# A change to a kernel

A Trainium2 kernel in raw Bass. Each change is traced through the code before it is run; then its result is given, and at the end why.

## The inputs

From the reference program:

~~~python
D_MODEL = 1024
BATCH = 1
SEQ = 512
DEPTH = 1
DEC_BATCH = 8
DEC_SEQ = 16
PAST_LEN = 1024
CHUNK = 64
GLA_BLOCK = 16
EPS = 1e-6
SSD_HEADS = 16
SSD_HEAD_DIM = 64
SSD_INNER = SSD_HEADS * SSD_HEAD_DIM
SSD_GROUPS = 2
SSD_STATE = 128
SSD_CONV = 4
SSD_CONV_DIM = SSD_INNER + 2 * SSD_GROUPS * SSD_STATE
GLA_HEADS = 4
GLA_DK = 128
GLA_DV = 256
GLA_RANK = 16
GLA_TAU = 16.0
ML_HEADS = 4
ML_DK = 256
ML_DV = 256
ML_INNER = ML_HEADS * ML_DV
FFN_HIDDEN = -(-8 * D_MODEL // (3 * 256)) * 256
IN_SPLITS = (SSD_INNER, SSD_CONV_DIM, SSD_HEADS,
             GLA_HEADS * GLA_DK, GLA_HEADS * GLA_DK, GLA_HEADS * GLA_DV,
             GLA_HEADS * GLA_DV, GLA_RANK,
             ML_HEADS * ML_DK, ML_HEADS * ML_DK, ML_INNER,
             ML_HEADS, ML_HEADS, ML_INNER,
             3 * D_MODEL)
IN_DIM = sum(IN_SPLITS)
kernel_name = 'gated_parallel_ssd_gla_mlstm_stream_step'
~~~

The reference program's inputs, by name, type and shape:

~~~text
x_prompt: float32 [1, 512, 1024]
x_sample: float32 [8, 16, 1024]
c_prompt: float32 [1, 1024]
c_sample: float32 [8, 1024]
state_ssd_conv: float32 [1, 8, 3, 1536]
state_ssd: float32 [1, 8, 16, 64, 128]
state_gla: float32 [1, 8, 4, 128, 256]
state_mlstm_c: float32 [1, 8, 4, 256, 256]
state_mlstm_n: float32 [1, 8, 4, 256]
state_mlstm_m: float32 [1, 8, 4]
w_ada: float32 [1, 1024, 6144]
b_ada: float32 [1, 6144]
g_pre_mix: float32 [1, 1024]
g_post_mix: float32 [1, 1024]
g_pre_ffn: float32 [1, 1024]
g_post_ffn: float32 [1, 1024]
w_in: float32 [1, 1024, 12840]
ssd_conv_w: float32 [1, 4, 1536]
ssd_conv_b: float32 [1, 1536]
ssd_dt_bias: float32 [1, 16]
ssd_a_log: float32 [1, 16]
ssd_d: float32 [1, 16]
ssd_norm: float32 [1, 1024]
gla_w_gate: float32 [1, 16, 512]
gla_b_gate: float32 [1, 512]
gla_norm: float32 [1, 1024]
ml_b_i: float32 [1, 4]
ml_b_f: float32 [1, 4]
ml_b_o: float32 [1, 1024]
ml_norm: float32 [1, 1024]
b_branch: float32 [1, 3072]
w_br_ssd: float32 [1, 1024, 1024]
w_br_gla: float32 [1, 1024, 1024]
w_br_ml: float32 [1, 1024, 1024]
w_out: float32 [1, 1024, 1024]
w_ffn_gate: float32 [1, 1024, 2816]
w_ffn_up: float32 [1, 1024, 2816]
w_ffn_down: float32 [1, 2816, 1024]
~~~

## The kernel

This version passes the check below. Parts that the changes do not touch are left out, as marked.

~~~python
from contextlib import ExitStack
import numpy as np
import concourse.bass as bass
from concourse import mybir
F32 = mybir.dt.float32
F32R = mybir.dt.float32r
BF16 = mybir.dt.bfloat16
ALU = mybir.AluOpType
ACT = mybir.ActivationFunctionType
AX = mybir.AxisListType.X
P = 128
D = 1024
KT = D // P
SEQ, DEC_B, DEC_S = 512, 8, 16
T = SEQ + DEC_B * DEC_S
NT = T // P
NPT = SEQ // P
HALF = T // 2
NSTREAM = 1 + DEC_B
# ... lines 20 to 27 left out
CB = 512
# ... lines 29 to 54 left out
        same = seg[:, None] == seg[None, :]
# ... lines 56 to 78 left out
    def sem(self, name):
        if name not in self.sems:
            self.sems[name] = self.stack.enter_context(self.nc.semaphore(self.tag + name))
        return self.sems[name]
# ... lines 83 to 97 left out
def over(ap, axis, n):
    ap = ap.unsqueeze(axis)
    shape = list(ap.shape)
    shape[axis] = n
    return ap.to_broadcast(shape)
def rows_of(ap, n):
    return ap.partition_broadcast(n)
ADA_FIRST = 2 * D // CB
ADA_ALL = 6 * D // CB
QUADS = 4
QW = QUADS * CB
def ada_product(nc, acc, c_t, w, k):
    for j in range(QUADS):
        last = nc.tensor.matmul(acc[j * 32:(j + 1) * 32, :], c_t[:, k, :], w[:, j * CB:(j + 1) * CB],
                                start=(k == 0), stop=(k == KT - 1))
    return last
# ... lines 114 to 119 left out
        self.nc, self.stack, self.tag, self.all, self.shared, self.own = nc, stack, tag, sems, shared, {}
        self.single = single
    def sem(self, name):
        if self.shared is None or name in self.single:
            return self.all.sem(self.tag + name)
        if name not in self.own:
            self.own[name] = self.shared.take()
        return self.own[name]
# ... lines 128 to 137 left out
class Stage:
    PREV = ()
# ... lines 140 to 143 left out
    def end(self, eng):
        eng.drain().then_inc(self.m.sem("finished"), 1)
CW = 256
WINO_BANK = (0, 1, 4, 2, 3, 0, 3)
class Chunk:
    def __init__(self, kind, how, pieces, dst=0, units=None):
        self.kind, self.how, self.pieces, self.dst = kind, how, pieces, dst
        self.n_units = units or (4 if kind == "CM" else NT)
class Projection:
# ... lines 153 to 158 stand in the diff
        E = m.sem
        self.raw = m.sb("raw", [P, 2, KT, CW])
        self.hi = m.sb("hi", [P, 2, KT, CW], F32R)
        self.lo = m.sb("lo", [P, 2, KT, CW], F32R)
        self.acc = m.ps("acc", [P, 2, 512])
        self.tm_out = m.sb("tm_out", [P, self.RING, CW])
        self.cm_out = m.sb("cm_out", [P, self.RING, HALF])
# ... lines 166 to 171 stand in the diff
        self.tabulate()
    def how(self, u):
        return self.chunks[self.units[u][0]].how
    def tabulate(self):
        U, N = len(self.units), len(self.chunks)
        self.first, self.final = [None] * N, [None] * N
        self.ring, self.nth, self.bank, self.rank = [], [], [], []
        seen, tm, cm, used = {}, 0, 0, [0] * 8
        for u, (n, x) in enumerate(self.units):
# ... lines 181 to 183 left out
            self.nth.append(seen.get(how, 0))
            seen[how] = self.nth[-1] + 1
# ... lines 186 to 194 stand in the diff
        u_out = self.first[self.first_of("out")]
        self.blocks, self.free_at, held, at = {}, {}, [None] * 8, None
        for n, c in enumerate(self.chunks):
# ... lines 198 to 240 left out
        self.index = {job: k for k, job in enumerate([(0, 0), (0, 1)] + [job for sp in self.splits for job in sp])}
# ... lines 242 to 245 left out
    def buffers(self, n):
        s = self.slot[n]
        if s >= 2:
            c = slice((s - 2) * CW, (s - 1) * CW)
            own = self.merge.yt[0]
            return self.raw_x[:, s - 2], own[0][:, :, c], own[1][:, :, c]
        return self.raw[:, s], self.hi[:, s], self.lo[:, s]
    def load(self, sp, n):
        s = self.slot[n]
        before = [k for k in range(n) if self.slot[k] == s]
# ... lines 256 to 264 left out
    def split_hi(self, act, n, q):
        if self.chunks[n].how in ("wino", "down"):
            return self.block_hi(act, n, q)
        raw, hi, _ = self.buffers(n)
# ... lines 269 to 276 left out
        self.nc.scalar.activation(hi[:, k, 0:w], raw[:, k, 0:w], ACT.Copy).then_inc(self.hi_done, 1)
    def split_lo(self, dve, n, q):
        if self.chunks[n].how in ("wino", "down"):
            return self.block_lo(dve, n, q)
        raw, hi, lo = self.buffers(n)
        w, k = self.width(n), slice(4 * q, 4 * q + 4)
        dve.wait_ge(self.hi_done, self.index[n, q] + 1)
        self.nc.vector.tensor_tensor(lo[:, k, 0:w], raw[:, k, 0:w], hi[:, k, 0:w].bitcast(F32), ALU.subtract
                                     ).then_inc(self.lo_done, 1)
# ... lines 286 to 294 left out
        own = self.blocks[n, q]
        flat = part[:].rearrange("p s k c -> p (s k c)")[:, own[0] * 512:(own[-1] + 1) * 512]
        return flat if self.chunks[n].how == "down" else flat.rearrange("p (k c) -> p k c", k=4)
    def block_hi(self, act, n, q):
# ... lines 299 to 303 left out
        self.nc.scalar.activation(self.block(self.hi, n, q), self.block_source(n, q), ACT.Copy).then_inc(self.hi_done, 1)
    def block_lo(self, dve, n, q):
        if self.chunks[n].how == "wino":
            self.ffn.sum(dve, n, q)
        dve.wait_ge(self.hi_done, self.index[n, q] + 1)
        self.nc.vector.tensor_tensor(self.block(self.lo, n, q), self.block_source(n, q),
                                     self.block(self.hi, n, q).bitcast(F32), ALU.subtract).then_inc(self.lo_done, 1)
    def out(self, u):
        b = self.bank[u]
        return self.acc[:, b] if b < 2 else self.mx[:, b - 2]
    def unit_out(self, n, x):
        return self.out(self.first[n] + x)[:, 0:HALF]
    def multiply(self, pe, u):
# ... lines 317 to 319 left out
        hi, lo = self.buffers(n)[1:] if c.how not in ("wino", "down") else (None, None)
        if c.how == "wino":
            pe.wait_ge(self.lo_done, self.index[n, x] + 1)
        elif u == self.first[n]:
            pe.wait_ge(self.lo_done, self.index[n, self.last_job[n]] + 1)
        if self.rank[u]:
            pe.wait_ge(self.read[self.bank[u]], self.rank[u])
# ... lines 327 to 330 left out
        ahi, alo = self.acts(c)
# ... lines 332 to 335 left out
        elif c.how == "up":
            self.norm.ready(pe, x)
        if c.kind == "CM":
# ... lines 339 to 347 stand in the diff
        else:
            tok = slice(x * P, (x + 1) * P)
            out = self.out(u)[:, 0:CW]
            for k in range(KT):
                nc.tensor.matmul(out, ahi[:, k, tok], lo[:, k], start=(k == 0), stop=False)
# ... lines 353 to 360 left out
    def evicted(self, eng, u):
        eng.wait_ge(self.read[self.bank[u]], self.rank[u] + 1)
    def act_unit(self, act, u):
# ... lines 364 to 369 left out
            self.act_late(act, u - 1)
        if u >= 2:
# ... lines 372 to 378 stand in the diff
            self.ring_free(act, u)
            if c.how == "copy_cm":
                nc.scalar.activation(out, acc[:, 0:HALF], ACT.Copy).then_inc(read, 1)
# ... lines 382 to 385 left out
        elif c.how in ("copy_tm", "silu_tm"):
# ... lines 387 to 389 left out
            if c.how == "copy_tm":
                nc.scalar.activation(out, acc[:, 0:CW], ACT.Copy).then_inc(read, 1)
            else:
                nc.scalar.activation(out, acc[:, 0:CW], ACT.Tanh, scale=0.5).then_inc(self.tanh_done, 1)
# ... lines 394 to 408 left out
    def act_late(self, act, u):
        how = self.how(u)
        if how == "bias_tm":
            out = self.tm_out[:, self.ring[u] % self.RING, :]
            self.evicted(act, u)
            self.nc.scalar.activation(out, out, ACT.Tanh, scale=0.5).then_inc(self.biased, 1)
# ... lines 415 to 424 left out
        if c.how in self.CM:
# ... lines 426 to 430 left out
        elif c.how in self.TM:
# ... lines 432 to 436 left out
    def dve_unit(self, dve, u):
        nc = self.nc
        n, x = self.units[u]
# ... lines 440 to 446 stand in the diff
            nc.vector.scalar_tensor_tensor(out, out, 1.0, acc[:, 0:CW], ALU.add, ALU.mult).then_inc(read, 1)
        elif c.how == "bias_tm":
# ... lines 449 to 470 left out
        if u and c.how not in ("wino", "down", "merge"):
            self.dve_late(dve, u - 1)
    def dve_late(self, dve, u):
        how = self.how(u)
# ... lines 475 to 498 left out
    def take_early(self, act, u):
        n, x = self.units[u]
        act.wait_ge(self.acc_full, u + 1)
        self.conv.take(act, self.chunks[n].dst + x // 2, x % 2, self.out(u), self.read[self.bank[u]])
    def warm_load(self, sp, n):
        self.load(sp, n)
# ... lines 505 to 513 stand in the diff
        r = self.ring[u]
        eng.wait_ge(self.cm_stored[r % self.RING], 16 * (r // self.RING + 1))
# ... lines 516 to 522 stand in the diff
        self.hi, self.lo, self.c_t, self.table, self.masks, self.table_src = *acts, c_t, table, masks, table_src
        self.c_all, self.x_rows, self.b_ada, self.mods, self.negs = c_all, x_rows, b_ada, mods, negs
        self.w_k = w_ada[0].rearrange("(k p) n -> p k n", p=P)
        self.x, self.xt = x, xt
        self.w = m.sb("w", [P, KT, QW])
        self.c_rows, self.c_silu = m.sb("c_rows", [NSTREAM, D]), m.sb("c_silu", [NSTREAM, D])
        self.junk = m.sb("junk", [P, D])
        self.bias, self.rows = m.sb("bias", [P, CB]), m.sb("rows", [P, CB])
        self.stat = m.sb("stat", [P, NT, 3])
# ... lines 532 to 539 stand in the diff
            sp.dma_start(self.c_rows[s:NSTREAM if s else 1, :], self.c_all[s]).then_inc(E("c_in"), 16)
# ... lines 541 to 553 stand in the diff
    def act_start(self, act):
        E, nc = self.m.sem, self.nc
        self.conv.load_rows(act)
        act.wait_ge(E("c_in"), 32)
        nc.scalar.activation(self.c_silu[:], self.c_rows[:], ACT.Silu).then_inc(E("silu"), 1)
        for t in range(NT + 1):
# ... lines 560 to 563 left out
            if t:
                for q in range(2):
                    act.wait_ge(E("tr"), 2 * (t - 1) + q + 1)
                    nc.scalar.activation(self.xt[:, 4 * q:4 * q + 4, (t - 1) * P:t * P],
                                         self.mx[:, 2 * ((t - 1) % 2) + q, :].rearrange("p (k c) -> p k c", k=4), ACT.Copy
# ... lines 569 to 586 stand in the diff
        nc.gpsimd.memset(self.power[:], -0.5)
        pool.drain()
        for t in range(NT):
            pool.wait_ge(E("squared"), t + 1)
# ... lines 591 to 596 stand in the diff
        nc.vector.memset(self.c_t[:], 0.0)
        dve.drain()
        dve.wait_ge(E("ct_tr"), 1)
        nc.vector.tensor_copy(self.c_t[:, :, 0:NSTREAM], self.ct_ps).then_inc(E("c_t"), 1)
        for t in range(NT):
            dve.wait_ge(E("rstd"), t + 1)
# ... lines 603 to 637 stand in the diff
        nc.vector.tensor_copy(self.masks[:, 0, :], self.ident)
        nc.vector.tensor_copy(self.masks[:, 1:, :], self.negs)
    @property
    def ct_ps(self):
        return self.proj.acc[:, 0, 0:KT * NSTREAM].rearrange("p (k s) -> p k s", k=KT)
    def pe_start(self, pe):
        E, nc = self.m.sem, self.nc
# ... lines 645 to 650 left out
        for t in range(NT):
            pe.wait_ge(E("xs"), t + 1)
            for q in range(2):
                if t >= 2:
                    pe.wait_ge(E("turned"), 2 * (t - 2) + q + 1)
                for k in range(4):
                    last = nc.tensor.transpose(self.mx[:, 2 * (t % 2) + q, k * P:(k + 1) * P],
                                               self.x[:, t, (4 * q + k) * P:(4 * q + k + 1) * P], self.ident)
                last.then_inc(E("tr"), 1)
# ... lines 660 to 682 stand in the diff
    NR = NH + 5
    STEPS = [("conv", c) for c in range(XBC // P + 2)]
    def __init__(self, nc, m, consts, mx, keep, br_rows, sources, outs, early_rows, keep_cols):
        self.nc, self.m, self.ident, self.mx = nc, m, consts("ident"), mx
        self.sources, self.outs, self.br_rows = sources, outs, br_rows
        self.x_tm, self.b_tm, self.bc_cm, self.br_bias, self.norm_cols, self.g_cols, self.pre_cols = keep
        NC, NH, NR = self.NC, self.NH, self.NR
        self.rows, self.bias_rows = early_rows[0:NR, 0:XBC], early_rows[0:8 * KT, XBC:XBC + P]
        self.cols = keep_cols
        self.raw_p = m.sb("raw_p", [P, 2, HIST + SEQ])
        self.raw_s = m.sb("raw_s", [P, 2, DEC_B, HIST + DEC_S])
        self.sums = m.sb("sums", [P, 2, T])
        self.conv = m.sb("conv", [P, 2, T])
# ... lines 696 to 698 left out
        E = m.sem
        self.rows_in, self.cols_tr, self.cols_ready = E("rows_in"), E("cols_tr"), E("cols_ready")
        self.summed, self.silu_done, self.tok_tr, self.tok_read = E("summed"), E("silu_done"), E("tok_tr"), E("tok_read")
        self.tail_read, self.taken, self.out_stored = E("tail_read"), E("taken"), E("out_stored")
    def bank(self, c):
# ... lines 704 to 713 left out
    def pe_start(self, pe):
# ... lines 715 to 718 left out
        self.nc.tensor.transpose(self.mx[:, 5, 384:384 + 8 * KT], self.bias_rows, self.ident[0:8 * KT, 0:8 * KT]
                                 ).then_inc(self.cols_tr, 1)
# ... lines 721 to 723 left out
    def dve_cols(self, dve):
        nc = self.nc
        dve.wait_ge(self.cols_tr, 1)
# ... lines 727 to 730 left out
        nc.vector.tensor_copy(self.cols[:], self.mx[:, 5, 0:self.NC * self.NR].rearrange(
            "p (c r) -> p c r", c=self.NC)).then_inc(self.cols_ready, 1)
        dve.wait_ge(self.cols_ready, 1)
    def take(self, act, c, half, acc, read):
        nc, s = self.nc, c % 2
        if half == 0:
            if c >= 2:
                act.wait_ge(self.summed, c - 1)
            nc.scalar.activation(self.raw_p[:, s, HIST:HIST + HALF], acc[:, 0:HALF], ACT.Copy).then_inc(read, 1)
# ... lines 740 to 742 left out
        nc.scalar.activation(self.raw_s[:, s, :, HIST:], acc[:, cut:HALF].rearrange("p (b t) -> p b t", b=DEC_B),
                             ACT.Copy).then_inc(read, 1)
        act.drain().then_inc(self.taken, 1)
    def dve(self, dve, step):
# ... lines 747 to 750 left out
        raw_p, raw_s, sums, tail = self.raw_p, self.raw_s, self.sums, self.tail
        col = self.cols[:, c, :]
# ... lines 753 to 783 left out
        at = self.bank(c) * 512
# ... lines 785 to 794 left out
        at = self.bank(c) * 512
# ... lines 796 to 814 left out
    def over(self, eng):
        eng.wait_ge(self.tok_read, self.NC)
        eng.wait_ge(self.out_stored, 32)
class Ssd(Stage):
# ... lines 819 to 828 left out
        self.nc, self.m, self.consts, self.masks, self.mx = nc, m, consts, masks, mx
# ... lines 830 to 836 left out
        self.xdt, self.xt, self.xd = m.sb("xdt", [P, D]), m.sb("xt", [P, D]), m.sb("xd", [P, D])
# ... lines 838 to 851 left out
        rows = lambda ap: ap.rearrange("(c a) (g j h) q n -> a g c (h q) j n", a=2, g=G, h=2)
# ... lines 853 to 859 left out
    def half(self, ap, g):
        return ap[:, g * 512:(g + 1) * 512]
    def over(self, eng):
        E = self.m.sem
        eng.wait_ge(E("y_out0"), 16 * 3)
        eng.wait_ge(E("y_out1"), 16 * 2)
        eng.wait_ge(E("st_out"), 16)
        for s in range(2):
            eng.wait_ge(E("s_out%d" % s), 128)
# ... lines 869 to 873 left out
        E = self.m.sem
# ... lines 875 to 880 left out
        E, kind = self.m.sem, step[0]
# ... lines 882 to 912 left out
        E, nc = self.m.sem, self.nc
# ... lines 914 to 924 left out
        E, i, g = self.m.sem, gi // 2, gi % 2
# ... lines 926 to 930 left out
        E, nc, sm, kind = self.m.sem, self.nc, self.sm, step[0]
# ... lines 932 to 951 left out
        elif kind in ("a", "b"):
# ... lines 953 to 979 left out
        E, i = self.m.sem, qi // 4
# ... lines 981 to 983 left out
        for part, da in enumerate((self.da_hi[:].bitcast(F32), self.da_lo[:])):
# ... lines 985 to 987 left out
        E = self.m.sem
# ... lines 989 to 994 left out
        part = self.w[:, g, 4 * half:4 * half + 4, :]
# ... lines 996 to 998 left out
        E, i, g = self.m.sem, gi // 2, gi % 2
# ... lines 1000 to 1003 left out
        E, i, g = self.m.sem, gi // 2, gi % 2
# ... lines 1005 to 1012 left out
        E, i, g = self.m.sem, gi // 2, gi % 2
# ... lines 1014 to 1018 left out
        E, i, g = self.m.sem, gi // 2, gi % 2
# ... lines 1020 to 1025 left out
        E = self.m.sem
# ... lines 1027 to 1031 left out
    def dve(self, dve, step):
        E, nc, sm, kind = self.m.sem, self.nc, self.sm, step[0]
# ... lines 1034 to 1103 left out
        elif kind == "turn":
            own = lambda ap, a: ap.rearrange("p (c a t) -> p c a t", c=4, a=2)[:, :, a, :]
            tok = slice(self.LAST * P, NT * P)
# ... lines 1107 to 1130 left out
        E, nc, sq = self.m.sem, self.nc, self.sq[:, i % 2]
# ... lines 1132 to 1136 left out
        E, kind = self.m.sem, step[0]
# ... lines 1138 to 1142 left out
        E, nc = self.m.sem, self.nc
# ... lines 1144 to 1148 left out
        nc.tensor.matmul(out, self.masks("ident"), over(self.masks("negst" + late), 1, 4), start=True, stop=False)
        if qi >= 2:
            pe.wait_ge(E("w"), qi)
        for part in range(2):
# ... lines 1153 to 1155 left out
        E, i, g = self.m.sem, gi // 2, gi % 2
# ... lines 1157 to 1167 left out
    def pe(self, pe, step):
        E, nc, sm, kind = self.m.sem, self.nc, self.sm, step[0]
        H, cut, mx = self.H, NPT * self.H, self.mx
# ... lines 1171 to 1187 left out
        elif kind == "a":
            _, i, g = step
            gi, tok = 2 * i + g, slice(i * P, (i + 1) * P)
# ... lines 1191 to 1263 left out
class Gla(Stage):
    H, V, W, LAST = GLA_H, GLA_V, GLA_H * P, NT - 1
# ... lines 1266 to 1271 left out
    def __init__(self, nc, m, consts, mx, small_cm, pt, pm, w_gate, b_gate, state_in, state_prompt, state_sample, y_out,
                 landed, gr_landed):
        self.nc, self.m, self.consts, self.mx, self.small_cm = nc, m, consts, mx, small_cm
        self.pm, self.w_gate, self.b_gate, self.y_out, self.landed = pm, w_gate, b_gate, y_out, landed
        self.gr_landed = gr_landed
        H, V, W = self.H, self.V, self.W
# ... lines 1278 to 1292 left out
        rows = lambda ap: ap.rearrange("(c a) h k v -> a h k c v", a=2)
# ... lines 1294 to 1301 left out
    def out(self, h):
        return self.mx[:, 4 + h // 2, (h % 2) * self.V:(h % 2 + 1) * self.V]
# ... lines 1304 to 1309 left out
    def over(self, eng):
        E = self.m.sem
        eng.wait_ge(E("y_out"), 16 * NT)
        eng.wait_ge(E("st_out"), 16)
        for s in range(self.SB):
            eng.wait_ge(E("s_out%d" % s), 32)
    def load(self, sp, i):
        E, s, tok = self.m.sem, i % 2, slice(i * P, (i + 1) * P)
# ... lines 1318 to 1322 left out
        E, s, tok = self.m.sem, i % 2, slice(i * P, (i + 1) * P)
# ... lines 1324 to 1332 left out
        E = self.m.sem
# ... lines 1334 to 1336 left out
        E, kind = self.m.sem, step[0]
# ... lines 1338 to 1373 left out
        E = self.m.sem
# ... lines 1375 to 1381 left out
        E, nc, kind = self.m.sem, self.nc, step[0]
# ... lines 1383 to 1420 left out
        E, nc, sq = self.m.sem, self.nc, self.sq
# ... lines 1422 to 1426 left out
        E, nc, kind, W = self.m.sem, self.nc, step[0], self.W
# ... lines 1428 to 1456 left out
        E, nc, n = self.m.sem, self.nc, self.NL[i]
# ... lines 1458 to 1477 left out
        E, nc, n = self.m.sem, self.nc, self.NL[i]
# ... lines 1479 to 1489 left out
        E = self.m.sem
# ... lines 1491 to 1501 left out
        E, nc, kind, H = self.m.sem, self.nc, step[0], self.H
# ... lines 1503 to 1562 left out
        E, nc, kind, H, V = self.m.sem, self.nc, step[0], self.H, self.V
# ... lines 1564 to 1590 left out
    def pe_tile(self, pe, i, t):
        E, nc, n, H = self.m.sem, self.nc, self.NL[i], self.H
        qk, v, ident = self.qk[:, i % 2], self.v[:, i % 2], self.consts("ident")
# ... lines 1594 to 1648 left out
class Mlstm(Stage):
# ... lines 1650 to 1652 left out
    G, F, MI, WI, EM, WT, DC, DEN, REC = range(9)
# ... lines 1654 to 1662 left out
        self.nc, self.m, self.consts, self.masks, self.mx, self.small_tm = nc, m, consts, masks, mx, small_tm
# ... lines 1664 to 1687 left out
        rows = lambda ap: ap.rearrange("(c e) h (a p) k -> e h c p a k", e=2, p=P)
        self.c_rows, self.c_new_rows = rows(c_in), rows(out_sample[0])
    def over(self, eng):
        E = self.m.sem
        eng.wait_ge(E("y_out"), 16 * NT)
        eng.wait_ge(E("pc_out"), 16 * self.H)
        eng.wait_ge(E("p_out"), 16 * (self.H + 3))
        for s in range(3):
            eng.wait_ge(E("c_out%d" % s), 64 * ((self.NI - s + 2) // 3))
    def load(self, sp, i):
        E, s, tok = self.m.sem, i % 2, slice(i * P, (i + 1) * P)
# ... lines 1699 to 1702 left out
        E = self.m.sem
# ... lines 1704 to 1716 left out
        E = self.m.sem
# ... lines 1718 to 1720 left out
        E, kind, H = self.m.sem, step[0], self.H
# ... lines 1722 to 1770 left out
    def act_squares(self, act, i):
        E = self.m.sem
# ... lines 1773 to 1775 left out
        for h in range(self.H):
            self.nc.scalar.activation(self.junk[:, h], self.y[:, h * self.V:(h + 1) * self.V], ACT.Square,
                                      scale=self.sm[:, i % 2, self.REC, h:h + 1], accum_out=self.sq[:, 0, h:h + 1])
        act.drain().then_inc(E("squared"), 1)
    def act(self, act, step):
        E, nc, kind, H = self.m.sem, self.nc, step[0], self.H
# ... lines 1782 to 1790 left out
        elif kind == "wts":
# ... lines 1792 to 1799 left out
            for h in range(H):
                last = nc.scalar.activation(self.w[:, h, :], self.mx[:, 1, h * P:(h + 1) * P], ACT.Exp,
                                            bias=self.u[:, i, h:h + 1])
# ... lines 1803 to 1844 left out
        E, nc, sq = self.m.sem, self.nc, self.sq
# ... lines 1846 to 1858 left out
        E, nc, sm = self.m.sem, self.nc, self.sm[:, i % 2]
# ... lines 1860 to 1874 left out
        E = self.m.sem
# ... lines 1876 to 1885 left out
        E, nc, kind, H = self.m.sem, self.nc, step[0], self.H
# ... lines 1887 to 2001 left out
        self.nc.tensor.matmul(out, self.masks("ident"), over(self.masks(mask + late), 1, self.H), start=True, stop=False)
        for h in range(self.H):
            last = self.nc.tensor.matmul(out[:, h * P:(h + 1) * P], over(k[:, h], 1, P), self.consts("ident"),
                                         start=False, stop=(h == self.H - 1))
        return last
    def pe(self, pe, step):
        E, nc, kind, H, mx = self.m.sem, self.nc, step[0], self.H, self.mx
        ident = self.consts("ident")
# ... lines 2010 to 2145 left out
class AdaRest(Stage):
# ... lines 2147 to 2149 left out
    def __init__(self, nc, m, consts, mx, c_t, w_ada, b_ada, mod, mod_cols, g_cols, more):
        self.mx, self.ident, self.mod_cols, self.g_cols = mx, consts("ident"), mod_cols, g_cols
        self.nc, self.m, self.c_t, self.mod, self.acc = nc, m, c_t, mod, mx[:, 5, :]
        self.w_k = w_ada[0].rearrange("(k p) n -> p k n", p=P)
        self.b_src = b_ada[0, ADA_FIRST * CB:]
        self.w = m.sb("w", [P, self.NB, QW])
        self.rows = m.sb("rows", [P, self.NG, CB])
        self.w_in = [m.sem("in0"), m.sem("in1")] + more
        self.b_in, self.product, self.row_done, self.stored = (m.sem("b_in"), m.sem("product"), m.sem("row_done"),
                                                               m.sem("stored"))
# ... lines 2160 to 2166 stand in the diff
        c = ADA_FIRST * CB + (n // KT) * QW
        sp.dma_start(self.w[:, n % self.NB], self.w_k[:, n % KT, c:c + QW]).then_inc(self.w_in[n % self.NB], 16)
    def sp(self, sp, step):
        if step[0] == "cols":
            return
        n = step[1]
        if n == 0:
            for g in range(self.NG):
                for j in range(QUADS):
                    c = (g * QUADS + j) * CB
                    sp.dma_start(self.rows[j * 32:(j + 1) * 32, g, :], rows_of(self.b_src[c:c + CB], 32)
                                 ).then_inc(self.b_in, 16)
# ... lines 2179 to 2182 left out
        if n + 1 == self.NG * KT:
            sp.wait_ge(self.row_done, self.NG)
            for g in range(self.NG):
                for j in range(QUADS):
                    c = (ADA_FIRST + g * QUADS + j) * CB
                    sp.dma_start(self.mod[:, c:c + CB], self.rows[j * 32:j * 32 + NSTREAM, g, :]).then_inc(self.stored, 16)
# ... lines 2189 to 2191 left out
        at = D + part * D + k * P
        return at // QW, (at % QW) // CB, at % CB
    def pe(self, pe, step):
        if step[0] == "cols":
            pe.wait_ge(self.row_done, self.NG)
            for part in range(2):
                if part:
                    pe.wait_ge(self.m.sem("cols_tr"), 1)
# ... lines 2200 to 2204 left out
                pe.drain().then_inc(self.m.sem("cols_tr"), 1)
            return
        n = step[1]
        pe.wait_ge(self.w_in[n % self.NB], 16 * (n // self.NB + 1))
        if n == KT:
            pe.wait_ge(self.row_done, 1)
        ada_product(self.nc, self.acc, self.c_t, self.w[:, n % self.NB], n % KT).then_inc(self.product, 1)
    def dve(self, dve, step):
        if step[0] == "cols":
            dve.wait_ge(self.m.sem("cols_tr"), 2)
            for h in range(2):
                k, cols = slice(4 * h, 4 * h + 4), self.turned(h)[:, :, :, 0:NSTREAM]
# ... lines 2217 to 2221 left out
        if n % KT == KT - 1:
            g = n // KT
            dve.wait_ge(self.b_in, 16 * QUADS * self.NG)
            dve.wait_ge(self.product, KT * (g + 1))
# ... lines 2226 to 2231 left out
class Small(Stage):
    STEPS = [("small", 0)]
    def __init__(self, nc, m, consts, mx, small_cm, small_tm, last_unit, proj):
        self.nc, self.m, self.mx, self.ident = nc, m, mx, consts("ident")
        self.small_cm, self.small_tm, self.last_unit, self.proj = small_cm, small_tm, last_unit, proj
    def over(self, eng):
# ... lines 2238 to 2244 stand in the diff
        last.then_inc(self.m.sem("tr"), 1)
    def dve(self, dve, step):
# ... lines 2247 to 2254 left out
class Merge(Stage):
# ... lines 2256 to 2258 left out
        self.nc, self.m, self.mx, self.ident = nc, m, mx, consts("ident")
        self.ys, self.gt, self.norm_cols, self.proj, self.first = ys, gt, norm_cols, proj, first
# ... lines 2261 to 2270 left out
    def over(self, eng):
        pass
# ... lines 2273 to 2310 left out
    def act(self, act, step):
# ... lines 2312 to 2316 left out
        for k in range(KT):
            last = self.nc.scalar.activation(self.yt[i][0][:, k, t * P:(t + 1) * P],
                                             self.mx[:, 2 * (n % 2) + k // 4, (k % 4) * P:(k % 4 + 1) * P], ACT.Copy,
                                             scale=self.norm_cols[:, i * KT + k:i * KT + k + 1])
# ... lines 2321 to 2335 left out
    def ready(self, pe, nth):
        i, c = nth // 16, nth % 16
        if c < 2:
            pe.wait_ge(self.m.sem("yt_lo"), i * NT + (3 if c == 0 else NT))
# ... lines 2340 to 2357 left out
    def split_hi(self, act, nth):
        E = self.m.sem
        hi, _, src = self.split(nth)
# ... lines 2361 to 2363 left out
    def split_lo(self, dve, nth):
        E = self.m.sem
        hi, lo, src = self.split(nth)
        dve.wait_ge(E("m_hi"), nth - 32 + 1)
        self.nc.vector.tensor_tensor(lo, src, hi.bitcast(F32), ALU.subtract).then_inc(E("m_lo"), 1)
class Norm(Stage):
# ... lines 2370 to 2386 left out
    def over(self, eng):
        pass
# ... lines 2389 to 2448 left out
    def dve(self, dve, step):
# ... lines 2450 to 2468 left out
        elif kind == "turn":
# ... lines 2470 to 2473 left out
            wide = lambda part, q: self.mod_cols[:, part, 4 * q:4 * q + 4, s].unsqueeze(3).to_broadcast([P, 4, n, P // n])
# ... lines 2475 to 2498 left out
    def ready(self, pe, x):
        pe.wait_ge(self.m.sem("lo"), 2 * 3 if x // 2 == 0 else 2 * NT)
class Ffn(Stage):
    NG = FF // P
    STEPS = [("turned", k) for k in range(5)] + [("start", 0), ("rows", 0), ("x1", 0)] + [("last", t) for t in range(NT)]
    FIRST = 3
    P1, U, V, W, G0, G1, F0, F1 = range(8)
    HELD = 3
# ... lines 2507 to 2520 left out
    def over(self, eng):
        pass
# ... lines 2523 to 2549 left out
    def product(self, k, n, x):
        return self.f[:, k % 2] if self.proj.chunks[n].how == "up" else self.temps[:, self.F1 if x // 2 else self.F0]
# ... lines 2552 to 2560 left out
    def split_lo(self, dve, k, n, x):
        E = self.m.sem
        dve.wait_ge(E("f_hi"), k + 1)
        self.nc.vector.tensor_tensor(self.place(1, n, x), self.product(k, n, x), self.place(0, n, x).bitcast(F32),
                                     ALU.subtract).then_inc(E("f_lo"), 1)
# ... lines 2566 to 2583 left out
    def multiply_quarter(self, pe, n, x, out, acc_full):
# ... lines 2585 to 2587 left out
        if x in (1, 0, 5):
            ks, tok = (slice(4, 8), slice(0, HALF)) if x == 0 else (slice(0, 4), slice(0, HALF)) if x == 1 else \
                (slice(4, 8), second)
            ahi, alo = hi[:, ks, tok], lo[:, ks, tok]
        else:
            part = {2: 0, 4: 2, 6: 1, 3: 3}[x]
            pe.wait_ge(self.m.sem("t_lo"), part + 1)
            ahi, alo = self.t_hi[:, part], self.t_lo[:, part]
# ... lines 2596 to 2616 left out
    def dve_quarter(self, dve, u, n, x, acc, read):
        E, nc, proj, w = self.m.sem, self.nc, self.proj, self.proj.chunks[n].dst - self.FIRST
        bank, free = lambda q: proj.unit_out(n, q), lambda q: proj.read[WINO_BANK[q]]
# ... lines 2620 to 2646 left out
    def multiply(self, pe, nth, n, x, out, acc_full):
# ... lines 2648 to 2650 left out
        tok, col = slice(t * P, (t + 1) * P), slice(c * CB, (c + 1) * CB)
# ... lines 2652 to 2717 left out
    def act(self, act, step):
# ... lines 2719 to 2724 left out
        for c in range(2):
            col = slice(c * CB, (c + 1) * CB)
# ... lines 2727 to 2742 left out
    def dve(self, dve, step):
# ... lines 2744 to 2753 left out
        for c in range(2):
            col = slice(c * CB, (c + 1) * CB)
# ... lines 2756 to 2764 left out
    def sp_tile(self, sp, t):
        E = self.m.sem
        for c in range(2):
            col = slice(c * CB, (c + 1) * CB)
# ... lines 2769 to 2786 left out
def layer(nc, products, consts, masks, act_hi, act_lo, proj, a, outs, c_t, mod, scratch, shared, x_rows, y_rows):
    pt, pm, gt, ys = scratch
    small_cm, small_tm, br_bias, norm_cols, g_cols, mod_cols, pre_cols, mods, table, x, xt, early_rows = shared
# ... lines 2790 to 2803 left out
    with ExitStack() as keep:
# ... lines 2805 to 2810 left out
        with ExitStack() as own:
            conv = Convolution(nc, area(own, "cv_", early), consts, mx, (x_tm, b_tm, bc_cm, br_bias, norm_cols, g_cols, pre_cols),
# ... lines 2813 to 3064 left out
def kernel(**inputs):
# ... lines 3066 to 3073 left out
    args["table"] = nc.dram_tensor("in_table", (P, CONST_ALL + (len(MASKS) - 1) * P), F32, kind="ExternalInput").ap()
# ... lines 3075 to 3078 left out
~~~

## The check

Each version is built for the chip and then run in the instruction-level simulator with its race detector on. The run must end, and the outputs must be finite and agree with the reference within bounds. A version can fail by a data race, a semaphore race, a deadlock, NaN or inf, wrong values, a read of memory that it has not written, or a refusal by the build. The simulator fills memory that was never written with NaN and refuses most reads of bytes that still belong to an earlier tile.

## Change 1, to the kernel above

~~~diff
--- before.py
+++ after.py
@@ -153,6 +153,7 @@
     RING = 4
     TM = ("copy_tm", "silu_tm", "bias_tm")
     CM = ("copy_cm", "gate_cm")
+    OPENING = (2, 3)
     def __init__(self, nc, m, chunks, order, pt, pm, gt):
         self.nc, self.m, self.chunks, self.units = nc, m, chunks, order
         self.pt, self.pm, self.gt = pt, pm, gt
@@ -166,6 +167,7 @@
         self.hi_done, self.lo_done, self.acc_full = E("hi_done"), E("lo_done"), E("acc_full")
         self.loaded = [E("loaded%d" % s) for s in range(4)]
         self.read = [E("read%d" % b) for b in range(2)]
+        self.opening_read = E("opening_read")
         self.tanh_done, self.biased = E("tanh_done"), E("biased")
         self.tm_stored = [E("tm_stored%d" % r) for r in range(self.RING)]
         self.cm_stored = [E("cm_stored%d" % r) for r in range(self.RING)]
@@ -186,9 +188,10 @@
             self.ring.append(cm if how in self.CM else tm if how in self.TM else None)
             cm, tm = cm + (how in self.CM), tm + (how in self.TM)
             b = WINO_BANK[x] if how == "wino" else u % 2 if how != "down" else 5 + x if x < 3 else (x - 3) % 4
+            b = 2 + u if u in self.OPENING else b
             self.bank.append(b)
             self.rank.append(used[b])
-            used[b] += how != "down" or x >= Ffn.HELD
+            used[b] += (how != "down" or x >= Ffn.HELD) and u not in self.OPENING
         self.tm, self.cm = tm, cm
         self.slot, self.load_count, counts, std = [], [], [0] * 4, []
         self.splits, self.loads = [[] for _ in range(U)], [[] for _ in range(U)]
@@ -339,9 +342,9 @@
             half, j = (x // 2, x % 2) if c.how == "up" else (x % 2, x // 2)
             tok, col = slice(half * HALF, (half + 1) * HALF), slice(j * P, (j + 1) * P)
             out = self.out(u)[:, 0:HALF]
-            for k in range(KT):
+            for k in range(4 if n == 0 else 0, KT):
                 if n == 0:
-                    self.head.ready(pe, u, x, k)
+                    self.head.ready(pe, x, k)
                 nc.tensor.matmul(out, lo[:, k, col], ahi[:, k, tok], start=(k == 0), stop=False)
                 nc.tensor.matmul(out, hi[:, k, col], alo[:, k, tok], start=False, stop=False)
                 last = nc.tensor.matmul(out, hi[:, k, col], ahi[:, k, tok], start=False, stop=(k == KT - 1))
@@ -372,7 +375,7 @@
             self.act_store(act, u - 2)
             if self.units[u - 2][1] == 6 and self.how(u - 2) == "wino":
                 self.ffn.split_hi(act, 2 * self.chunks[self.units[u - 2][0]].dst + 1, self.units[u - 2][0], 2)
-        acc, read = self.out(u), self.read[self.bank[u]]
+        acc, read = self.out(u), self.opening_read if u in self.OPENING else self.read[self.bank[u]]
         if c.how in self.CM:
             out = self.cm_out[:, self.ring[u] % self.RING, :]
             act.wait_ge(self.acc_full, u + 1)
@@ -440,7 +443,7 @@
         c = self.chunks[n]
         for k, q in self.splits[u]:
             self.split_lo(dve, k, q)
-        acc, read = self.out(u), self.read[self.bank[u]]
+        acc, read = self.out(u), self.opening_read if u in self.OPENING else self.read[self.bank[u]]
         if c.how == "silu_tm":
             out = self.tm_out[:, self.ring[u] % self.RING, :]
             dve.wait_ge(self.tanh_done, self.nth[u] + 1)
@@ -505,9 +508,23 @@
     def warm_hi(self, act):
         for q in range(2):
             self.split_hi(act, 0, q)
-    def warm_lo(self, dve):
-        for q in range(2):
-            self.split_lo(dve, 0, q)
+    def warm_lo(self, dve, q):
+        self.split_lo(dve, 0, q)
+    def first_half(self, pe, u):
+        nc = self.nc
+        n, x = self.units[u]
+        hi, lo = self.buffers(n)[1:]
+        ahi, alo = self.acts(self.chunks[n])
+        half, j = x % 2, x // 2
+        tok, col = slice(half * HALF, (half + 1) * HALF), slice(j * P, (j + 1) * P)
+        out = self.out(u)[:, 0:HALF]
+        if u == 0:
+            pe.wait_ge(self.lo_done, self.index[n, 0] + 1)
+        for k in range(4):
+            self.head.ready(pe, x, k)
+            nc.tensor.matmul(out, lo[:, k, col], ahi[:, k, tok], start=(k == 0), stop=False)
+            nc.tensor.matmul(out, hi[:, k, col], alo[:, k, tok], start=False, stop=False)
+            nc.tensor.matmul(out, hi[:, k, col], ahi[:, k, tok], start=False, stop=False)
     def warm_prime(self, dve):
         pass
     def store_landed(self, eng, u):
@@ -516,7 +533,7 @@
     def first_of(self, how):
         return [n for n, c in enumerate(self.chunks) if c.how == how][0]
 class Head(Stage):
-    ORDER = [(0, k) for k in range(KT)] + [(2, 0)] + [(1, k) for k in range(KT)]
+    ORDER = [[(0, 4 * h + k) for k in range(4)] + [(2, h)] + [(1, 4 * h + k) for k in range(4)] for h in range(2)]
     def __init__(self, nc, m, consts, mx, proj, conv, acts, c_t, table, masks, table_src, c_all, x_rows, w_ada, b_ada,
                  mods, negs, x, xt):
         self.nc, self.m, self.mx, self.ident, self.proj, self.conv = nc, m, mx, consts("ident"), proj, conv
@@ -532,8 +549,10 @@
         self.power = m.sb("power", [P, 1])
     def over(self, eng):
         pass
-    def w_in(self, k):
-        return self.m.sem("w_in%d" % k)
+    def w_in(self, h, k):
+        return self.m.sem("w_in%d" % (4 * h + k // 2))
+    def half(self, w, h):
+        return w.rearrange("p (a h c) -> p a h c", a=2, h=2)[:, :, h]
     def sp_start(self, sp):
         E = self.m.sem
         for s in range(2):
@@ -541,13 +560,15 @@
         sp.dma_start(self.table[:, 0:P], self.table_src[:, 0:P]).then_inc(E("ident_in"), 16)
         for t in range(NT):
             sp.dma_start(self.x[:, t], self.x_rows(t)).then_inc(E("x_in%d" % t), 16)
-        for k in range(KT):
-            sp.dma_start(self.w[:, k], self.w_k[:, k, 0:QW]).then_inc(self.w_in(k), 16)
-            if k == 1:
-                for j in range(QUADS):
-                    sp.dma_start(self.bias[j * 32:(j + 1) * 32, :], rows_of(self.b_ada[0, j * CB:(j + 1) * CB], 32)
-                                 ).then_inc(E("b_in"), 16)
         self.proj.load(sp, 0)
+        for h in range(2):
+            for k in range(KT):
+                sp.dma_start(self.half(self.w[:, k], h), self.half(self.w_k[:, k, 0:QW], h)).then_inc(self.w_in(h, k), 16)
+                if h == 0 and k == 1:
+                    for g in range(QUADS):
+                        c = g % 2 * D + g // 2 * CB
+                        sp.dma_start(self.bias[g * 32:(g + 1) * 32, :], rows_of(self.b_ada[0, c:c + CB], 32)
+                                     ).then_inc(E("b_in"), 16)
         self.proj.load(sp, 1)
         sp.dma_start(self.table[:, P:], self.table_src[:, P:CONST_ALL]).then_inc(E("table_in"), 16)
         sp.dma_start(self.negs, self.table_src[:, CONST_ALL:].rearrange("p (j c) -> p j c", c=P)).then_inc(E("table_in"), 16)
@@ -569,18 +590,20 @@
                                          ).then_inc(E("turned"), 1)
         self.proj.warm_hi(act)
         act.drain()
-        act.wait_ge(E("cols"), 1)
-        for part, k in self.ORDER:
-            if part == 2:
-                act.wait_ge(E("moved"), 1)
-                last = nc.scalar.activation(self.hi[:, :, SEQ:T], self.xt[:, :, SEQ:T], ACT.Copy)
-            else:
-                at = (slice(None), k, slice(0, HALF) if part == 0 else slice(HALF, SEQ))
-                last = nc.scalar.activation(self.hi[at], self.xt[at], ACT.Identity, bias=self.mods[:, 0, k, 0:1],
-                                            scale=self.mods[:, 1, k, 0:1])
-            last.then_inc(E("hi"), 1)
-            if (part, k) in ((0, KT - 1), (1, 2)):
-                self.proj.take_early(act, 1 if part else 0)
+        for h in range(2):
+            act.wait_ge(E("cols"), h + 1)
+            for part, k in self.ORDER[h]:
+                if part == 2:
+                    act.wait_ge(E("moved"), h + 1)
+                    at = (slice(None), slice(4 * h, 4 * h + 4), slice(SEQ, T))
+                    last = nc.scalar.activation(self.hi[at], self.xt[at], ACT.Copy)
+                else:
+                    at = (slice(None), k, slice(0, HALF) if part == 0 else slice(HALF, SEQ))
+                    last = nc.scalar.activation(self.hi[at], self.xt[at], ACT.Identity, bias=self.mods[:, 0, k, 0:1],
+                                                scale=self.mods[:, 1, k, 0:1])
+                last.then_inc(E("hi"), 1)
+        for u in range(2):
+            self.proj.take_early(act, u)
         self.end(act)
     def pool_start(self, pool):
         E, nc, stat = self.m.sem, self.nc, self.stat
@@ -591,6 +614,14 @@
             nc.gpsimd.tensor_scalar(stat[:, t, 1:2], stat[:, t, 0:1], 1.0 / D, EPS, ALU.mult, ALU.add)
             pool.drain()
             nc.gpsimd.tensor_tensor(stat[:, t, 2:3], stat[:, t, 1:2], self.power[:], ALU.pow).then_inc(E("rstd"), 1)
+        for h in range(2):
+            k = slice(4 * h, 4 * h + 4)
+            own = self.xt[:, k, SEQ:T].rearrange("p k (b s) -> p k b s", b=DEC_B)
+            wide = lambda part: self.mods[:, part, k, 1:NSTREAM].unsqueeze(3).to_broadcast([P, 4, DEC_B, DEC_S])
+            pool.wait_ge(E("cols"), h + 1)
+            nc.gpsimd.tensor_tensor(own, own, wide(1), ALU.mult)
+            pool.drain()
+            nc.gpsimd.tensor_tensor(own, own, wide(0), ALU.add).then_inc(E("moved"), 1)
         self.end(pool)
     def dve_start(self, dve):
         E, nc = self.m.sem, self.nc
@@ -603,35 +634,32 @@
             nc.vector.tensor_scalar(self.x[:, t], self.x[:, t], self.stat[:, t, 2:3], None, ALU.mult).then_inc(E("xs"), 1)
         self.conv.dve_cols(dve)
         dve.wait_ge(E("b_in"), 16 * QUADS)
-        dve.wait_ge(E("product"), 1)
-        nc.vector.tensor_tensor(self.rows[:], self.proj.acc[:, 1], self.bias[:], ALU.add).then_inc(E("rows"), 1)
-        dve.wait_ge(E("cols_tr"), 1)
-        for j in range(QUADS):
-            part, k = j // 2, slice(4 * (j % 2), 4 * (j % 2) + 4)
-            cols = self.mx[:, j, 0:4 * 32].rearrange("p (k s) -> p k s", k=4)[:, :, 0:NSTREAM]
-            if part == 0:
-                nc.vector.tensor_copy(self.mods[:, 0, k], cols)
-            else:
-                nc.vector.scalar_tensor_tensor(self.mods[:, 1, k], cols, 1.0, over(self.conv.pre_cols[:, k], 2, NSTREAM),
-                                               ALU.add, ALU.mult)
-        dve.drain().then_inc(E("cols"), 1)
-        self.proj.warm_lo(dve)
-        own = self.xt[:, :, SEQ:T].rearrange("p k (b s) -> p k b s", b=DEC_B)
-        wide = lambda part: self.mods[:, part, :, 1:NSTREAM].unsqueeze(3).to_broadcast([P, KT, DEC_B, DEC_S])
-        for n, (part, k) in enumerate(self.ORDER):
-            if part == 2:
-                nc.vector.tensor_tensor(own, own, wide(1), ALU.mult)
-                dve.drain()
-                nc.vector.tensor_tensor(own, own, wide(0), ALU.add).then_inc(E("moved"), 1)
-            dve.wait_ge(E("hi"), n + 1)
-            if part == 2:
-                at = (slice(None), slice(None), slice(SEQ, T))
-            else:
-                at = (slice(None), k, slice(0, HALF) if part == 0 else slice(HALF, SEQ))
-                nc.vector.tensor_scalar(self.xt[at], self.xt[at], self.mods[:, 1, k, 0:1], self.mods[:, 0, k, 0:1],
-                                        ALU.mult, ALU.add)
-                dve.drain()
-            nc.vector.tensor_tensor(self.lo[at], self.xt[at], self.hi[at].bitcast(F32), ALU.subtract).then_inc(E("lo"), 1)
+        for h in range(2):
+            if h:
+                self.proj.warm_lo(dve, 1)
+            own = slice(64 * h, 64 * h + 64)
+            dve.wait_ge(E("product"), h + 1)
+            nc.vector.tensor_tensor(self.rows[own], self.mx[own, 4 + h, :], self.bias[own], ALU.add).then_inc(E("rows"), 1)
+            if h == 0:
+                self.proj.warm_lo(dve, 0)
+            dve.wait_ge(E("cols_tr"), h + 1)
+            k = slice(4 * h, 4 * h + 4)
+            cols = self.mx[:, h, 0:8 * 32].rearrange("p (a k s) -> p a k s", a=2, k=4)[:, :, :, 0:NSTREAM]
+            nc.vector.tensor_copy(self.mods[:, 0, k], cols[:, 0])
+            nc.vector.scalar_tensor_tensor(self.mods[:, 1, k], cols[:, 1], 1.0, over(self.conv.pre_cols[:, k], 2, NSTREAM),
+                                           ALU.add, ALU.mult)
+            dve.drain().then_inc(E("cols"), 1)
+            for n, (part, k) in enumerate(self.ORDER[h]):
+                dve.wait_ge(E("hi"), len(self.ORDER[0]) * h + n + 1)
+                if part == 2:
+                    at = (slice(None), slice(4 * h, 4 * h + 4), slice(SEQ, T))
+                else:
+                    at = (slice(None), k, slice(0, HALF) if part == 0 else slice(HALF, SEQ))
+                    nc.vector.tensor_scalar(self.xt[at], self.xt[at], self.mods[:, 1, k, 0:1], self.mods[:, 0, k, 0:1],
+                                            ALU.mult, ALU.add)
+                    dve.drain()
+                nc.vector.tensor_tensor(self.lo[at], self.xt[at], self.hi[at].bitcast(F32), ALU.subtract
+                                        ).then_inc(E("lo"), 1)
         self.conv.dve_start(dve)
         self.end(dve)
         dve.wait_ge(E("table_in"), 32)
@@ -660,23 +688,37 @@
         self.conv.pe_start(pe)
         pe.wait_ge(E("c_t"), 1)
         for k in range(KT):
-            pe.wait_ge(self.w_in(k), 16)
-            last = ada_product(nc, self.proj.acc[:, 1], self.c_t, self.w[:, k], k)
-        last.then_inc(E("product"), 1)
-        pe.wait_ge(E("rows"), 1)
+            self.product(pe, 0, k)
         pe.wait_ge(E("turned"), 2 * NT)
-        for j in range(QUADS):
-            rows = slice(32 * j, 32 * j + 32)
+        self.columns(pe, 0)
+        pe.wait_ge(self.conv.cols_ready, 1)
+        for u, ks in enumerate(((0, 1), (2, 3), (4, 5), (6, 7))):
+            for k in ks:
+                self.product(pe, 1, k)
+            if u == QUADS - 1:
+                self.columns(pe, 1)
+            self.proj.first_half(pe, u)
+        self.end(pe)
+    def product(self, pe, h, k):
+        pe.wait_ge(self.w_in(h, k), 32)
+        for part in range(2):
+            g, c = 2 * h + part, part * D + h * CB
+            last = self.nc.tensor.matmul(self.mx[32 * g:32 * g + 32, 4 + h, :], self.c_t[:, k, :], self.w[:, k, c:c + CB],
+                                         start=(k == 0), stop=(k == KT - 1))
+        if k == KT - 1:
+            last.then_inc(self.m.sem("product"), 1)
+    def columns(self, pe, h):
+        pe.wait_ge(self.m.sem("rows"), h + 1)
+        for part in range(2):
+            g = 2 * h + part
+            rows = slice(32 * g, 32 * g + 32)
             for k in range(4):
-                last = nc.tensor.transpose(self.mx[:, j, k * 32:(k + 1) * 32], self.rows[rows, k * P:(k + 1) * P],
-                                           self.ident[rows, rows])
-        pe.drain().then_inc(E("cols_tr"), 1)
-        self.end(pe)
-    def ready(self, pe, u, x, k):
-        if x == 0:
-            pe.wait_ge(self.m.sem("lo"), k + 1)
-        elif u == 2:
-            pe.wait_ge(self.m.sem("lo"), KT + 1 + k + 1)
+                self.nc.tensor.transpose(self.mx[:, h, (4 * part + k) * 32:(4 * part + k + 1) * 32],
+                                         self.rows[rows, k * P:(k + 1) * P], self.ident[rows, rows])
+        pe.drain().then_inc(self.m.sem("cols_tr"), 1)
+    def ready(self, pe, x, k):
+        if x < 2:
+            pe.wait_ge(self.m.sem("lo"), len(self.ORDER[0]) * (k // 4) + 5 * x + k % 4 + 1)
 class Convolution(Stage):
     NC = XBC // P
     NH = DEC_B * HIST
@@ -2160,7 +2202,7 @@
     def over(self, eng):
         eng.wait_ge(self.stored, 16 * QUADS * self.NG)
     def begin(self, eng):
-        eng.wait_ge(self.PREV[0].m.sem("cols_tr"), 1)
+        eng.wait_ge(self.PREV[0].m.sem("cols_tr"), 2)
     def load(self, sp, n):
         if n >= self.NB:
             sp.wait_ge(self.product, n - self.NB + 1)
@@ -2238,7 +2280,7 @@
         pass
     def pe(self, pe, step):
         for u in (self.last_unit - 1, self.last_unit):
-            pe.wait_ge(self.proj.read[u % 2], u // 2 + 1)
+            self.proj.evicted(pe, u)
         for t in range(NT):
             last = self.nc.tensor.transpose(self.mx[:, 0, t * SMALL:(t + 1) * SMALL],
                                             self.small_cm[:, t * P:(t + 1) * P], self.ident[0:SMALL, 0:SMALL])
~~~

### Trace

1. The diff, hunk by hunk.
- `OPENING = (2, 3)` and a new semaphore `opening_read`.
- `tabulate`: units 2 and 3 get banks 4 and 5, which `out` maps to `mx[:, 2]` and `mx[:, 3]`; they are not counted in `used`.
- `multiply`: chunk 0 runs only k = 4..7; `ready` loses `u`.
- `act_unit`, `dve_unit`: units 2 and 3 increment `opening_read`.
- `warm_lo` takes one half; new `first_half` issues k = 0..3 of a unit.
- `ORDER` becomes two lists of 9 entries.
- `w_in(h, k)`: 8 semaphores, two DMAs each; new `half`.
- `sp_start`: 16 half loads, reordered bias, `load(sp, 0)` earlier.
- `act_start`: loop over h; `take_early` after it.
- `pool_start`: takes over the decode-token modulation of `xt`.
- `dve_start`: loop over h, reading `mx[own, 4 + h]` and `mx[:, h]`.
- `pe_start`, `product`, `columns`, `ready`: rewritten.
- `AdaRest.begin` waits `cols_tr` 2; `Small.pe` uses `evicted`.

2. Weight semaphores. `w_in(h, k)` is number `4h + k // 2`: (0,0) and (0,1) share 0, (1,6) and (1,7) share 7. Can a partial count pass? `pe.wait_ge(self.w_in(h, k), 32)` is the full total of the only two DMAs. The Trainium skill (DMA: Bandwidth & Descriptors) warns of shared semaphores only for intermediate values, so this one is safe.

3. Layout. QW = 2048 as `(a h c)` gives column `a*1024 + h*512`, and `product` reads `c = part * D + h * CB`. For g = 2h + part, the bias column `g % 2 * D + g // 2 * CB` is 0, 1024, 512, 1536, matching (h, part) = (0,0), (0,1), (1,0), (1,1). `columns` puts part p, tile k at `(4p + k) * 32`, which `(a k s)` with a = 2, k = 4 reads back.

4. Order on TensorE: x transposes, `conv.pe_start`, product 0, `columns(0)`, wait `cols_ready`; then products (1,0),(1,1), `first_half(0)`, products (1,2),(1,3), `first_half(1)`, products (1,4),(1,5), `first_half(2)`, products (1,6),(1,7), `columns(1)`, `first_half(3)`. Is there a cycle? `first_half(0)` waits `lo_done >= index[0,0] + 1 = 1`, given by `warm_lo(dve, 0)` after rows 1. It waits `lo` 1..4, and the unit with x = 1 waits 6..9, all given in VectorE's h = 0 pass, which needs `cols_tr` 1 and `hi` 1..9. VectorE's h = 1 pass waits `product` 2, which fires at (1,7). `columns(1)` waits `rows` 2, which follows. ScalarE's `take_early` waits `acc_full` 1, from `multiply(0)`, needing `lo` 10..13 and `lo_done` 2; both come before that point on their engines. No cycle forms.

5. `ready` numbers: `9 * (k // 4) + 5x + k % 4 + 1`. For x = 0: k = 0 gives 1, k = 7 gives 13. For x = 1: k = 0 gives 6, k = 4 gives 15, k = 7 gives 18. Entry 5 (and 14) is the decode part, entries 6..9 (15..18) the second prompt part. HALF = 320, so half 1 covers tokens 320..640, decode tokens included; entry 5 comes earlier on VectorE than entry 6, so the wait on 6 covers it. The unit order is left out; the new `ready` goes by x, and `take_early(act, u)` takes x from `self.units[u]`. The unit with x = 2 follows the waits of x = 0, and the one with x = 3 the waits of x = 1, on TensorE.

6. GpSimd modulation. `pool.wait_ge(E("cols"), h + 1)` orders `mods`. `xt` was written by ScalarE with `turned` up to 10, which TensorE waits for before `columns(0)`; `cols_tr` and `cols` carry the order on. All operands are SBUF. ScalarE waits `moved` h + 1, and VectorE reads that `xt` only after `hi`. The two Pool instructions have `pool.drain()` between them.

7. PSUM map in the head. `mx[:, 4]`: product 0, partitions 0..63. `mx[:, 5]`: product 1, partitions 64..127, which also holds the convolution's column transposes. `pe.wait_ge(self.conv.cols_ready, 1)` holds product 1 behind the copy in `dve_cols` that increments it. `mx[:, 0]` and `mx[:, 1]` are overwritten by `columns` after `turned >= 10`. Units 2 and 3 write `mx[:, 2]`, `mx[:, 3]` after the same wait. Unit 0 writes `acc[:, 0]`, where `ct_ps` lives, after `c_t >= 1`. The two parts of each product sit in different quadrants of one bank, so their `start` flags do not clear each other.

8. Open accumulation groups. Units 0..3 hold partial sums in `acc[:, 0]`, `acc[:, 1]`, `mx[:, 2]`, `mx[:, 3]`, while the interleaved starts and transposes go to `mx[:, 5]` and `mx[:, 1]`. No start touches one of these four open banks inside `pe_start`. In `multiply` with n = 0, k runs 4..7, so `start=(k == 0)` is never true and the sums continue, with `stop` at k = 7.

9. The transposes in `columns`. The old loop sent rows `32j..32j+32` to `mx[:, j]`: one bank per j. The new loop sends part 0 and part 1 both to `self.mx[:, h, ...]`. For h = 0, part 0 reads `rows[0:32]` and writes columns 0..127; part 1 reads `rows[32:64]` and writes columns 128..255 of the same bank, all 128 partitions in both cases. The operands start at partitions 0 and 32, and the Trainium skill (TensorE: Matmul & The Clock Gate) states that the row tile follows the operands' start partition and that matmuls on different row groups run concurrently. Does anything separate the parts? The loop `for part in range(2)` holds only the four transposes; `pe.drain()` stands after both parts. By contrast `AdaRest.pe` has `if part: pe.wait_ge(self.m.sem("cols_tr"), 1)` and a drain inside its part loop. The Trainium skill (PSUM — Partial Sum Buffer) states that different row tiles may not access one bank at once, that software must synchronise them, and that such writes into one bank and quadrant raise the collision error. The last transpose of part 0 and the first of part 1 are therefore an unordered pair in `mx[:, 0]`; h = 1 repeats it with row tiles 64 and 96 in `mx[:, 1]`.

10. Bank ranks. Units 2 and 3 take rank 0 and leave `used[4]`, `used[5]` at 0, so the later users of those banks keep their old ranks. Banks 0 and 1 now see units 0, 1, 4, 5 with ranks 0, 0, 1, 1; `Small.pe` follows through `evicted`, replacing `u // 2 + 1`, which would now be one too high.

11. `opening_read` has no wait in the diff. The next writer of `mx[:, 2]` and `mx[:, 3]` is ordered only by other waits, for instance `conv.taken`; those lines are left out. `take_early` and `take` use `self.read[self.bank[u]]` only for u = 0, 1 in the printed calls.

12. `AdaRest.begin` waits `cols_tr >= 2`, the new final count of two `columns` calls. Its bank `mx[:, 5]` was last read by the rows add, which precedes `cols_tr` 2.

13. Weighing. Counts, layout and waits close in steps 2 to 8. The fault of step 9 is present on every schedule and is met in `columns(pe, 0)`, early in the head, before any question of step 11 arises. The forecast is a PSUM bank conflict between two TensorE row tiles, reported as a data race; the remaining doubt is whether the check models row tiles on one engine.

Verdict before the run: it fails with a data race (chance of passing: 22 in 100).

### Result

The version failed with a data race.

~~~text
PsumBankConflict: PSUM bank conflict (core 0): PE WRITE(mx) and the earlier PE WRITE(mx) both use PSUM bank 2, partitions 0-31, and nothing orders them: the earlier instruction is PE instruction #81 and engine PE is only synchronized with PE instructions through #77. PSUM collision: two Tensor Engine matmuls from different row tiles (stationary operands at SBUF partitions 0 and 32, tiling mode 32x128) write the same PSUM bank quadrant (partitions 0-127 and 0-127) without ordering. The PE array runs different row tiles of one tiling mode concurrently; on trn2 this is NRT error 1004 (PSUM_COLLISION) at 4 or more fp32 columns per matmul and silently wrong sums at 1-2 columns.
Prior Instruction I-8023 :  PE Matmult out=[dt.float32@mx_set+96:[[3072, 128], [1, 32]]] in=[dt.float32@table_set:[[1810, 32], [1, 32]], dt.float32@hd_rows_set+384:[[512, 32], [1, 128]]] start_tensor_calc=True stop_tensor_calc=True is_transpose=True tile_size=(32, 128) tile_position=(0, 0) 
Current Instruction I-8024 :  PE Matmult out=[dt.float32@mx_set+128:[[3072, 128], [1, 32]]] in=[dt.float32@table_set+57952:[[1810, 32], [1, 32]], dt.float32@hd_rows_set+16384:[[512, 32], [1, 128]]] start_tensor_calc=True stop_tensor_calc=True is_transpose=True tile_size=(32, 128) tile_position=(32, 0) 
~~~

## Trying a fix

Step 9 found this fault: PE WRITE(mx) at offsets 96 and 128, stationary operands at SBUF partitions 0 and 32, is its pair in `mx[:, 0]`, the message's bank 2. Each part needs its own bank; indexing by `part` supplies that for both h.

~~~diff
--- before.py
+++ after.py
@@ -645,5 +645,5 @@
             dve.wait_ge(E("cols_tr"), h + 1)
             k = slice(4 * h, 4 * h + 4)
-            cols = self.mx[:, h, 0:8 * 32].rearrange("p (a k s) -> p a k s", a=2, k=4)[:, :, :, 0:NSTREAM]
+            cols = self.mx[:, 0:2, 0:4 * 32].rearrange("p a (k s) -> p a k s", k=4)[:, :, :, 0:NSTREAM]
             nc.vector.tensor_copy(self.mods[:, 0, k], cols[:, 0])
             nc.vector.scalar_tensor_tensor(self.mods[:, 1, k], cols[:, 1], 1.0, over(self.conv.pre_cols[:, k], 2, NSTREAM),
@@ -714,5 +714,5 @@
             rows = slice(32 * g, 32 * g + 32)
             for k in range(4):
-                self.nc.tensor.transpose(self.mx[:, h, (4 * part + k) * 32:(4 * part + k + 1) * 32],
+                self.nc.tensor.transpose(self.mx[:, part, k * 32:(k + 1) * 32],
                                          self.rows[rows, k * P:(k + 1) * P], self.ident[rows, rows])
         pe.drain().then_inc(self.m.sem("cols_tr"), 1)
~~~

Row tiles 0 and 32, then 64 and 96, now use separate banks. The second call reuses both banks, but its `rows` wait of 2 follows VectorE's drained read of the first columns, itself behind `cols_tr` 1. No count or space changes. The remaining risk is a second fault the early stop hid, mainly the reuse of `mx[:, 2]` and `mx[:, 3]` under `opening_read`; passing seems somewhat likelier than not. Chance of passing: 69 in 100.

The patched version passed the check.

The run confirms the patch: with `self.mx[:, part, ...]` the check met no unordered pair and the values agreed (the patched version was not run on a chip). It cures the fault and adds no order: the two row tiles may still run at once, and nothing of the change is given up. The forecast's `opening_read` worry rested on left-out lines; the check met no second fault.

## Why change 1 failed

The message states the rule of step 9: two row tiles of one tiling mode may not write one PSUM bank quadrant without ordering. Before the change each row group had its own bank, `self.mx[:, j, ...]`. A run on a chip would be harmed: at 32 fp32 columns the message gives error 1004 (not run).

The trace in hindsight. The forecast was right, by the real cause: step 9 decided it. The result settles the doubt of step 13: the check models row tiles on TensorE. Steps 5 and 11 rested on left-out lines (unit order, the waits before `mx[:, 2]` and `mx[:, 3]` are reused), as did parts of steps 7 and 10; the patched version leaves that code unchanged and passed, so the check met no fault there. The h = 1 repeat in step 9 was not reached in the failing run; the patch removes it too.

To carry over. When TensorE transposes or matmuls are packed into fewer PSUM banks, list each one's operand start partition, tiling mode and output bank; two row tiles of one tiling mode writing one bank and quadrant need separate banks, or a wait or an explicit drain between them.
